# A change to a kernel

A Trainium2 kernel in raw Bass. Each change is traced through the code before it is run; then its result is given, and at the end why.

## The inputs

From the reference program:

~~~python
D_MODEL = 1024
BATCH = 1
SEQ = 256
DEPTH = 2
GRID_W = 64
RMS_EPS = 1e-6
LB_FLOOR = 1e-12
MASK_VALUE = -1e30
A_DK = 128
A_DV = A_DK
A_WIDTH = D_MODEL // 2
A_HEADS = A_WIDTH // A_DK
HGRN_CHUNK = 32
B_DH = 64
B_WIDTH = D_MODEL - A_WIDTH
B_HEADS = B_WIDTH // B_DH
NA_KR = 8
NA_KC = 16
C_CONFIGS = ((128, 1), (512, 4), (2048, 16))
C_GROUPS = len(C_CONFIGS)
C_DH = 64
C_WIDTH = D_MODEL // 2
C_HPG = C_WIDTH // C_DH
ATTN_BLOCK = 128
POOL_WINDOWS = (2, 4, 8, 16)
POOL_CH = D_MODEL - C_WIDTH
POOL_GC = POOL_CH // len(POOL_WINDOWS)
D_FF = ((8 * D_MODEL // 3 + 255) // 256) * 256
FFN_CONV = 3
EVEN_IN = 5 * A_WIDTH + 3 * B_WIDTH
ODD_IN = 3 * C_GROUPS * C_WIDTH + POOL_CH
MIX_W = D_MODEL
N_EVEN = (DEPTH + 1) // 2
N_ODD = DEPTH // 2
kernel_name = 'hybrid_hgrn2_natten_dilated_pool_encoder'
F32 = jnp.float32
_drawn_inputs = setup_inputs
def setup_inputs(seed: int = 0) -> dict:
    key = jax.random.key(seed)
    ks = jax.random.split(key, 20)
    nrm = lambda k, shape, s=1.0: s * jax.random.normal(k, shape, F32)
    return {
        'x': nrm(ks[0], (BATCH, SEQ, D_MODEL)),
        'c': nrm(ks[1], (BATCH, D_MODEL)),
        'ada_w': nrm(ks[2], (DEPTH, D_MODEL, 6 * D_MODEL), 0.5 * D_MODEL ** -0.5),
        'ada_b': nrm(ks[3], (DEPTH, 6 * D_MODEL), 0.02),
        'norm_mix_g': 1.0 + nrm(ks[4], (DEPTH, D_MODEL), 0.1),
        'norm_ffn_g': 1.0 + nrm(ks[5], (DEPTH, D_MODEL), 0.1),
        'even_w_in': nrm(ks[6], (N_EVEN, D_MODEL, EVEN_IN), D_MODEL ** -0.5),
        'even_w_out': nrm(ks[7], (N_EVEN, MIX_W, D_MODEL), MIX_W ** -0.5),
        'hgrn_lb_logits': nrm(ks[8], (N_EVEN, A_WIDTH)),
        'hgrn_norm_g': 1.0 + nrm(ks[9], (N_EVEN, A_DV), 0.1),
        'na_rpb': nrm(ks[10], (N_EVEN, B_HEADS, 2 * NA_KR - 1, 2 * NA_KC - 1), 0.1),
        'odd_w_in': nrm(ks[11], (N_ODD, D_MODEL, ODD_IN), D_MODEL ** -0.5),
        'odd_w_out': nrm(ks[12], (N_ODD, MIX_W, D_MODEL), MIX_W ** -0.5),
        'pool_w': nrm(ks[13], (N_ODD, len(POOL_WINDOWS), POOL_GC, POOL_GC), POOL_GC ** -0.5),
        'pool_scale': 1.0 + nrm(ks[14], (N_ODD, POOL_CH), 0.1),
        'ffn_w_up': nrm(ks[15], (DEPTH, D_MODEL, 2 * D_FF), D_MODEL ** -0.5),
        'ffn_conv_w': nrm(ks[16], (DEPTH, FFN_CONV, D_FF), FFN_CONV ** -0.5),
        'ffn_conv_b': nrm(ks[17], (DEPTH, D_FF), 0.02),
        'ffn_w_down': nrm(ks[18], (DEPTH, D_FF, D_MODEL), D_FF ** -0.5),
        'final_norm_g': 1.0 + nrm(ks[19], (D_MODEL,), 0.1),
    }
def setup_inputs(seed=0):
    import zlib
    import numpy as np
    out = dict(_drawn_inputs(seed))
    spreads = {}
    factors = {'hgrn_norm_g': 3.635, 'na_rpb': 8.0, 'pool_scale': 3.041, 'ffn_conv_b': 8.0}
    for name, (base, spread) in spreads.items():
        noise = np.random.default_rng([zlib.crc32(name.encode()), seed]).standard_normal(out[name].shape)
        drawn = base * np.exp(spread * noise) if base else spread * noise
        out[name] = __import__('jax').numpy.asarray(drawn.astype(out[name].dtype))
    for name, factor in factors.items():
        out[name] = (out[name] * factor).astype(out[name].dtype)
    return out
~~~

## The kernel

This version passes the check below. Parts that the changes do not touch are left out, as marked.

~~~python
from contextlib import ExitStack
from functools import partial
import numpy as np
import concourse.bass as bass
from concourse import mybir
ALU = mybir.AluOpType
ACT = mybir.ActivationFunctionType
AX_X = mybir.AxisListType.X
F32 = mybir.dt.float32
F32R = mybir.dt.float32r
I32 = mybir.dt.int32
P = 128
D = 1024
T = 256
KT = D // P
# ... lines 16 to 19 left out
D_FF = 2816
FT = D_FF // P
GRID_W, NA_KR, NA_KC = 64, 8, 16
NA_HEADS, DH = 8, 64
# ... lines 24 to 27 left out
SCALE = DH ** -0.5
UNIT = 2048
RAW = 4
# ... lines 31 to 36 stand in the diff
HALVED = 4
EVEN = (10, 11, 12, 13, 14, 15, 2, 3, 4, 5, 0, 1, 6, 7, 8, 9)
# ... lines 39 to 42 left out
    return tuple(s for s in (2 * (p - NA_AT), 2 * (p - NA_AT) + 1) if 0 <= s < NA_STEPS)
ODD = (0, 2, 4, 6, 8, 10, 12, 14, 16, 18, 19, 1, 3, 5, 7, 9, 11, 13, 15, 17)
FIRST_HEADS, POOL_UNITS, LAST_SCORES = 9, 11, 17
# ... lines 46 to 51 left out
SB = 64
# ... lines 53 to 55 left out
RES = 4
STRIPS = 4
ROW = T + 2 * T // RES
C_ID, C_MEAN, C_EPS = 0, 128, 256
# ... lines 60 to 67 left out
V_C, V_ADAB = 0, 8
V_NMIX, V_NFFN, V_FIN, V_PSC, V_LB, V_HG, V_CB = 104, 120, 136, 144, 148, 152, 153
V_CW = 197
V_ALL = V_CW + 2 * 3 * FT
NORM_AT = (0, 11, 19, 30)
# ... lines 73 to 83 left out
    half, b = p // 64, p % 64
# ... lines 85 to 96 left out
    first = np.clip(c - NA_KC // 2, 0, GRID_W - NA_KC)
# ... lines 98 to 109 left out
def encoder(nc, x, c, ada_w, ada_b, norm_mix_g, norm_ffn_g, even_w_in, even_w_out, hgrn_lb_logits, hgrn_norm_g,
            na_rpb, odd_w_in, odd_w_out, pool_w, pool_scale, ffn_w_up, ffn_conv_w, ffn_conv_b, ffn_w_down,
            final_norm_g, consts_in, out):
    with ExitStack() as ctx:
        place = [(nc.sbuf_base + 63) // 64 * 64]
        def at(name, shape, dt, offset):
            return nc.alloc_sbuf_tensor_at(name, shape, dt, offset=offset)
# ... lines 117 to 123 left out
        def sem(name):
            return ctx.enter_context(nc.semaphore(name))
        w_raw = sb("w_raw", [P, RAW, UNIT])
        at_w = place[0]
        w_hi = sb("w_hi", [P, SPLIT, UNIT], F32R)
        w_lo = sb("w_lo", [P, SPLIT, UNIT], F32R)
        ada_raw = sb("ada_raw", [P, 2, 1024])
        mod_acc = sb("mod_acc", [P, 4096])
        xT = sb("xT", [P, KT, T])
# ... lines 133 to 136 left out
        mods = sb("mods", [P, 2, 48])
        gain = sb("gain", [P, 4, KT])
        rstd = sb("rstd", [P, T])
# ... lines 140 to 145 left out
        pstat = sb("pstat", [P, 4, 3, 2])
# ... lines 147 to 151 left out
        arena = place[0]
        assert arena + 69 * 1024 <= nc.sbuf_usable_end, (arena, nc.sbuf_usable_end)
        K = 1024
        squared = [at(f"squared{n}", [P, KT, T], F32, arena + first * K) for n, first in enumerate((60, 60, 60, 60))]
# ... lines 156 to 176 left out
        conv = at("conv", [P, 2, T], F32, arena + 44 * K)
        gated = at("gated", [P, 2, T], F32, arena + 46 * K)
        hid = at("hid", [P, 2, T], F32, arena + 48 * K)
        zo = at("zo", [P, N_OI, 512], F32, arena)
# ... lines 181 to 191 left out
        late_raw = at("late_raw", [P, 2, 1024], F32, arena + 52 * K)
        pool_hi = at("pool_hi", [P, KT // 2, T], F32R, arena + 56 * K)
# ... lines 194 to 199 stand in the diff
        big = ctx.enter_context(nc.psum_tensor("big", [P, 4, 512], F32))
        aux = ctx.enter_context(nc.psum_tensor("aux", [P, 2, 512], F32))
        halved_bank = [acc[:, 0], acc[:, 1], big[:, 0], big[:, 1]]
# ... lines 203 to 223 left out
        w_landed = [sem(f"w_landed{i}") for i in range(RAW)]
        s_hi, s_lo, w_used = sem("s_hi"), sem("s_lo"), sem("w_used")
# ... lines 226 to 233 left out
        gain_ready, norm_sq, norm_sum, rstd_ready, norm_mul, h_hi_ready, h_lo_ready = (
            sem("gain_ready"), sem("norm_sq"), sem("norm_sum"), sem("rstd_ready"), sem("norm_mul"), sem("h_hi_ready"),
# ... lines 236 to 241 stand in the diff
            sem("hid_lo_ready"))
# ... lines 243 to 259 left out
        def stream(eng, first, count, unroll, step):
            trips = count // unroll
            if trips > 1:
                with eng.Fori(0, trips) as i:
                    for j in range(unroll):
                        step(i, first + j)
            elif trips == 1:
                for j in range(unroll):
                    step(0, first + j)
            for j in range(trips * unroll, count):
                step(0, first + j)
# ... lines 271 to 281 left out
        def _(sp):
# ... lines 283 to 303 left out
            load_halves(2)
# ... lines 305 to 311 stand in the diff
                    dst = w_raw[:, slot, :].rearrange("p (k n) -> p k n", k=k)
                    for part in (slice(0, k // 2), slice(k // 2, k)):
                        sp.dma_start(dst[:, part, :], src[:, part, :]).then_inc(w_landed[slot], 16)
                else:
                    dst = w_raw[:, slot, :].rearrange("p (k h n) -> p k h n", k=KT, h=2)
                    for h in (0, 1):
                        sp.dma_start(dst[:, :, h, :], src[:, :, h, :]).then_inc(w_landed[slot], 16)
            def columns(w):
                return w.rearrange("(k p) n -> p k n", p=P)
            def project(w, first, count, skip=0):
                stream(sp, first + skip, count - skip, 4,
# ... lines 323 to 330 stand in the diff
                                                             .rearrange("u p k n -> p (u k) n")))
            def rest_tile(tile):
                sp.wait_ge(ada_used, ADA1 + tile - 1)
                k, q, slot = tile % KT, tile // KT, tile % 2
                sp.dma_start(ada_raw[:, slot, :], ada_w[0, k * P:(k + 1) * P, 2048 + q * 1024:3072 + q * 1024]).then_inc(
# ... lines 336 to 460 left out
        def _(act):
            def split_hi(i, n, parts=(0, 1)):
# ... lines 463 to 480 stand in the diff
                    rms_ready, 1)
            def norm(idx, shift):
                for k in range(KT):
                    act.wait_ge(norm_mul, (idx - 1) * KT + k + 1)
                    nc.scalar.activation(h_hi[:, k, :], work[:, k, :], ACT.Identity,
                                         bias=shift[:, k:k + 1]).then_inc(h_hi_ready, 1)
# ... lines 487 to 631 left out
            for b in (0, 1):
                act.wait_ge(gla_mean, b + 1)
                nc.scalar.activation(head_col[:, b, :], aux[:, b, 0:4], ACT.Sqrt,
                                     bias=consts[:, C_EPS:C_EPS + 1]).then_inc(gla_rms, 1)
            for b in (0, 1):
# ... lines 637 to 682 stand in the diff
                    act.wait_ge(turned, STEPS + r + 1)
                    if r >= 2:
                        act.wait_ge(attended, STEPS + r - 1)
                    nc.scalar.activation(cpt[:, r % 2, :], aux[:, r % 2, 0:ROW], ACT.Copy).then_inc(probs_kept, 1)
# ... lines 687 to 700 left out
            def heads_hi(half):
                act.wait_ge(out_placed, STEPS // 2 + 4 * (half + 1))
                nc.scalar.activation(h_hi[:, 2 * half:2 * half + 2, :], work[:, 2 * half:2 * half + 2, :],
                                     ACT.Copy).then_inc(h_hi_ready, 1)
# ... lines 705 to 711 stand in the diff
                        lane = slice(64 * side, 64 * side + 64)
                        for t in range(TT):
                            residue = (2 * t + side + (0 if u < 16 else 1)) % RES
                            ins = nc.scalar.activation(zo[lane, 14 + residue, u % 2 * 256:(u % 2 + 1) * 256],
                                                       acc[lane, p % 2, t * T:(t + 1) * T], ACT.Copy)
                    ins.then_inc(z_evicted, 1)
# ... lines 718 to 724 stand in the diff
                    dilated(s)
                if p == LAST_SCORES:
                    act.wait_ge(pool_mixed, 1)
                    for g in range(4):
                        nc.scalar.activation(work[:, 4 + g, :], big[:, g // 2, (g % 2) * T:(g % 2 + 1) * T], ACT.Copy,
                                             scale=vecs[:, V_PSC + g:V_PSC + g + 1]).then_inc(pool_taken, 1)
# ... lines 731 to 780 left out
        def _(dve):
# ... lines 782 to 786 left out
            def split_lo(i, n, parts=(0, 1), each=1):
                if isinstance(i, int) and n >= UNITS:
# ... lines 789 to 797 stand in the diff
                    before += ADA2 - ADA1 - ADA1_POOL
                dve.wait_ge(landed[slot], (i2 + t2 + 1 - before // 2) * 16)
                sums = mod_acc[:, q * 1024:(q + 1) * 1024]
                if fresh:
                    dve.tensor_scalar(sums, ada_raw[:, slot, :], cact[:, 0:1], None, ALU.mult).then_inc(ada_used, 1)
# ... lines 803 to 808 left out
            def take_mods(e, l, first, count, bank):
# ... lines 810 to 813 left out
                dve.tensor_tensor(by_strip(mods[:].rearrange("p l n -> p (l n)")[:, at:at + count]),
                                  bank[:, P:2 * P].rearrange("p (j r) -> p r j", j=STRIPS)[:, 0:count // STRIPS, :],
                                  by_strip(vecs[:, cols]), ALU.add).then_inc(mod_ready, 1)
                dve.wait_ge(mod_ready, e + 1)
            def make_gain(idx, l, first, v):
                dve.scalar_tensor_tensor(out=gain[:, idx, :], in0=mods[:, l, first:first + KT], scalar=1.0,
                                         in1=vecs[:, v:v + KT], op0=ALU.add, op1=ALU.mult).then_inc(gain_ready, 1)
# ... lines 821 to 833 stand in the diff
                                                 scalar=gain[:, idx, step:step + 1], in1=order(by_token)[1], op0=ALU.mult,
                                                 op1=ALU.mult).then_inc(norm_mul, 1)
                    if step < LAG:
                        continue
                    k = step - LAG
                    dve.wait_ge(h_hi_ready, NORM_AT[idx] + k + 1)
                    dve.scalar_tensor_tensor(out=h_lo[:, k, :], in0=work[:, k, :], scalar=shift[:, k:k + 1],
                                             in1=h_hi[:, k, :].bitcast(F32), op0=ALU.add,
                                             op1=ALU.subtract).then_inc(h_lo_ready, 1)
# ... lines 843 to 1036 left out
            mixed_lo(MIX_AT[0] + 2, slice(0, 2))
            head_scaled(1)
# ... lines 1039 to 1044 stand in the diff
                        k = 2 * (n - first - 1)
                        dve.wait_ge(norm_sq, KT * 2 * l + k + 2)
# ... lines 1047 to 1049 left out
                    for g in (0, 1):
# ... lines 1051 to 1053 left out
                        else:
                            dve.wait_ge(w_used, n + 1)
                        dve.scalar_tensor_tensor(out=xT[:, k, :], in0=acc[:, bank, g * T:(g + 1) * T],
# ... lines 1057 to 1063 stand in the diff
                if j < 24:
# ... lines 1065 to 1072 left out
                else:
# ... lines 1074 to 1081 stand in the diff
                    def step(i, n):
                        u = n - first_up
# ... lines 1084 to 1099 stand in the diff
                        dve.tensor_tensor(hid_lo[:, bass.ds(i * 4 + u, 1), :].rearrange("p u n -> p (u n)"),
                                          hid[:, a, :],
                                          hid_hi[:, bass.ds(i * 4 + u, 1), :].rearrange("p u n -> p (u n)").bitcast(F32),
# ... lines 1103 to 1109 stand in the diff
                    for u in range(N_UP):
# ... lines 1111 to 1119 left out
                if l == 0:
# ... lines 1121 to 1126 stand in the diff
                for k in range(KT):
                    if k < KT - 1:
                        dve.wait_ge(down_summed, 4 * l + k // 2 + 1)
                    else:
                        dve.wait_ge(w_used, first_down + N_DN)
                    summed = acc[:, 0, 0:T] if k == KT - 1 else big[:, k // 2, (k % 2) * T:(k % 2 + 1) * T]
# ... lines 1133 to 1145 stand in the diff
                    dve.wait_ge(turned, STEPS + s - 3)
# ... lines 1147 to 1158 left out
            for p in range(N_OI):
                for s in BESIDE.get(p, ()):
                    dilated(s)
                if p == LAST_SCORES + 1:
# ... lines 1163 to 1169 stand in the diff
                    j += 1
# ... lines 1171 to 1205 left out
        def _(pe):
            def three(dst, w, h, start, stop, swap=False):
                for n, (a, b) in enumerate(((w[0], h[0]), (w[0], h[1]), (w[1], h[0]))):
                    lhsT, rhs = (b, a) if swap else (a, b)
                    ins = pe.matmul(dst, lhsT, rhs, start=start and n == 0, stop=stop and n == 2, skip_group_check=True)
# ... lines 1211 to 1217 stand in the diff
                return h_hi[:, k, :], h_lo[:, k, :]
            def feature_major(n, a, h_from=None, order=range(KT), per=1, beside=()):
                steps = [(k, g) for k in order for g in (0, 1)] if h_from is not None else \
                    [(k, g) for g in (0, 1) for k in range(KT)]
                for count, (k, g) in enumerate(steps):
# ... lines 1223 to 1229 stand in the diff
                        beside[BREAKS[len(beside)].index(count + 1)]()
                ins.then_inc(w_used, 1)
            def token_major(n, a, order=None, beside=()):
                for t in range(TT):
# ... lines 1234 to 1240 stand in the diff
                            beside[BREAKS[len(beside)].index(count)]()
                ins.then_inc(w_used, 1)
            def staggered(k, t):
                return (h_hi[:, k, 64:192], h_lo[:, k, 64:192]) if t == 0 else (wrap_hi[:, k, :], wrap_lo[:, k, :])
            def units(first, start, count, form, freed, freed_base, fresh=2, h_from=None):
                def step(i, n):
                    split_ready(i, 2, n)
                    if not isinstance(i, int) or n - first >= fresh:
                        pe.wait_ge(freed, i * (2 * freed_per) + (freed_base + (n - first) * freed_per - freed_per))
                    form(n, (n - first) % 2, **({"h_from": h_from} if h_from is not None and n == start else {}))
                freed_per = 2 if freed is x_updated else 1
                head = min(count, max(0, first + fresh - start))
                for n in range(start, start + head):
                    step(0, n)
                stream(pe, start + head, count - head, 2, step)
# ... lines 1256 to 1260 left out
            def spread_rstd(idx):
                pe.wait_ge(rstd_ready, idx + 1)
                for t in range(TT):
# ... lines 1264 to 1270 stand in the diff
                        pe.wait_ge(sq_summed, base + ADDED - 1)
                    else:
# ... lines 1273 to 1293 stand in the diff
                ins.then_inc(w_used, 1)
# ... lines 1295 to 1338 left out
            def half_unit(n, part):
                q, k0 = 2 * (n % 2) + part, KT // 2 * (n // 2)
                pe.wait_ge(s_lo, 2 * n + part + 1)
                for k in range(k0, k0 + KT // 2):
                    pe.wait_ge(h_lo_ready, NORM_AT[0] + k + 1)
# ... lines 1344 to 1350 stand in the diff
            normed_x(0, 3)
            pe.wait_ge(cact_ready, 1)
            pe.wait_ge(scale_summed, 1)
            columns_of(KT, range(4), aux[:, 1]).then_inc(scale_gathered, 1)
# ... lines 1355 to 1452 left out
            def part_of(n, u, ks, ready, first=False, last=False):
                split_ready(0, 2, n)
                pe.wait_ge(h_lo_ready, ready)
# ... lines 1456 to 1462 stand in the diff
                    ins.then_inc(w_used, 1)
# ... lines 1464 to 1539 left out
            part_of(EO, 0, (0, 1), MIX_AT[0] + 2)
# ... lines 1541 to 1548 stand in the diff
                    pe.wait_ge(hid_lo_ready, i * 4 + (l * FT + 2 * u + 2))
                    last = isinstance(i, int) and u == N_DN - 1
                    order = [(kk, g) for g in range(KT) for kk in (0, 1)] if last else \
                        [(kk, g) for kk in (0, 1) for g in range(KT)]
                    for kk, g in order:
                        hk = bass.ds(i * 4 + (2 * u + kk), 1)
# ... lines 1555 to 1561 stand in the diff
                            ins.then_inc(down_summed, 1)
                    ins.then_inc(w_used, 1)
# ... lines 1564 to 1574 left out
                down_unit(0, first_down + N_DN - 1)
# ... lines 1576 to 1582 stand in the diff
                    f = g * 4 + h // 2
# ... lines 1584 to 1655 left out
            def beside_unit(p):
                if p == LAST_SCORES:
                    return (pool_mix,)
                if p == LAST_SCORES + 1:
                    return (second_heads, next_scores)
# ... lines 1661 to 1670 stand in the diff
                elif 16 <= u < 18:
# ... lines 1672 to 1678 stand in the diff
                for count, k in enumerate(ks):
# ... lines 1680 to 1686 stand in the diff
            pe.wait_ge(z_evicted, N_EI + N_OI - 1)
# ... lines 1688 to 1759 left out
~~~

## The check

Each version is built for the chip and then run in the instruction-level simulator with its race detector on. The run must end, and the outputs must be finite and agree with the reference within bounds. A version can fail by a data race, a semaphore race, a deadlock, NaN or inf, wrong values, a read of memory that it has not written, or a refusal by the build. The simulator fills memory that was never written with NaN and refuses most reads of bytes that still belong to an earlier tile.

## Change 1, to the kernel above

~~~diff
--- before.py
+++ after.py
@@ -31,6 +31,14 @@
 SPLIT = 2
 EI, EO, UP0, DN0, OI, OO, UP1, DN1, UNITS = (0, 16, 20, 42, 53, 73, 77, 99, 110)
 N_EI, N_EO, N_UP, N_DN, N_OI, N_OO = 16, 4, FT, FT // 2, 20, 4
+WHOLE = (UP0, OI, UP1)
+SPLITS = tuple(n for n in range(UNITS) if n not in WHOLE)
+RAISED = (0, 6, 4, 6)
+RAISED_W = T + 1
+def split_index(n):
+    return n - sum(x < n for x in WHOLE)
+def half_slot(n):
+    return split_index(n) % SPLIT
 ADA1, ADA2, ADA3, ADA4, ADAS = 16, 40, 64, 88, 96
 ADA1_POOL = 20
 EVEN_TILES = (0, 2, 2, 2, 2, 2, 2, 2, 2, 2, 2, 1, 1, 1, 1, 0)
@@ -194,6 +202,8 @@
         pool_lo = at("pool_lo", [P, KT // 2, T], F32R, arena + 52 * K)
         late_home = [ada_raw[:, 0, :], ada_raw[:, 1, :], late_raw[:, 0, :], late_raw[:, 1, :]]
         late_slot = [j % 4 if j < 12 else j % 2 for j in range(24)]
+        raised = at("raised", [P, KT, 264], F32, arena + 32 * K)
+        whole_shift = pstat[:, 0, 0, :]
         fin = work[:, 0:KT // 2, :].rearrange("p k t -> p (k t)").rearrange("p (k f) -> p k f", f=P)
         y_tok = at("y_tok", [P, TT, D], F32, arena + 52 * K)
         acc = ctx.enter_context(nc.psum_tensor("acc", [P, 2, 512], F32))
@@ -236,6 +246,9 @@
             sem("h_lo_ready"))
         rms_ready, gla_rms, rstd_spread = sem("rms_ready"), sem("gla_rms"), sem("rstd_spread")
         sq_added, half_used, sq_summed, fin_ready = sem("sq_added"), sem("half_used"), sem("sq_summed"), sem("fin_ready")
+        raised_early, raised_late, shift_placed = sem("raised_early"), sem("raised_late"), sem("shift_placed")
+        whole_scaled, whole_shifted, whole_ready = sem("whole_scaled"), sem("whole_shifted"), sem("whole_ready")
+        rstd_kept = sem("rstd_kept")
         z_evicted, x_updated, dve_chain = sem("z_evicted"), sem("x_updated"), sem("dve_chain")
         conv_mid, conv_taps, silu_ready, hid_ready, hid_hi_ready, hid_lo_ready = (
             sem("conv_mid"), sem("conv_taps"), sem("silu_ready"), sem("hid_ready"), sem("hid_hi_ready"),
@@ -305,7 +318,10 @@
             load_halves(3)
             def load(i, n, src, halves_of="k"):
                 if not (isinstance(i, int) and 4 * i + n < RAW):
-                    sp.wait_ge(s_lo, i * 8 + 2 * (n - RAW + 1))
+                    if n - RAW in WHOLE:
+                        sp.wait_ge(w_used, n - RAW + 1)
+                    else:
+                        sp.wait_ge(s_lo, i * 8 + 2 * split_index(n - RAW) + 2)
                 slot = n % RAW
                 if halves_of == "k":
                     k = src.shape[1]
@@ -323,8 +339,10 @@
                        lambda i, n: load(i, n, columns(w)[:, :, bass.ds(i * 1024 + (n - first) * 256, 256)]))
             def up(l, first):
                 w = ffn_w_up[l].rearrange("(k p) (h n) -> p k h n", p=P, h=2)
-                stream(sp, first, N_UP, 4,
-                       lambda i, n: load(i, n, w[:, :, :, bass.ds(i * 512 + (n - first) * P, P)], "h"))
+                step = lambda i, n: load(i, n, w[:, :, :, bass.ds(i * 512 + (n - first) * P, P)], "h")
+                for n in range(first, first + RAW + 1):
+                    step(0, n)
+                stream(sp, first + RAW + 1, N_UP - RAW - 1, 4, step)
             def down(l, first):
                 w = ffn_w_down[l].rearrange("(u k p) n -> u p k n", p=P, k=2)
                 stream(sp, first, N_DN, 4, lambda i, n: load(i, n, w[bass.ds(i * 4 + (n - first), 1)]
@@ -463,18 +481,34 @@
                 if isinstance(i, int) and n >= UNITS:
                     return
                 if not isinstance(i, int) or n >= SPLIT:
-                    act.wait_ge(w_used, i * 4 + n - SPLIT + 1)
+                    act.wait_ge(w_used, i * 4 + SPLITS[split_index(n) - SPLIT] + 1)
                 if isinstance(i, int) and n > 0 or not isinstance(i, int):
                     act.wait_ge(w_landed[n % RAW], (i + n // RAW + (1 if n % RAW else 0)) * 32)
                 for half in parts:
                     if isinstance(i, int) and n == 0:
                         act.wait_ge(first_landed[half], 16)
                     part = slice(half * UNIT // 2, (half + 1) * UNIT // 2)
-                    nc.scalar.activation(w_hi[:, n % SPLIT, part], w_raw[:, n % RAW, part], ACT.Copy).then_inc(s_hi, 1)
+                    nc.scalar.activation(w_hi[:, half_slot(n), part], w_raw[:, n % RAW, part], ACT.Copy).then_inc(s_hi, 1)
             def squares(idx, first=0, last=KT):
                 for k in range(first, last):
                     act.wait_ge(x_updated, KT * (idx - 1) + k + 1)
                     nc.scalar.activation(squared[idx - 1][:, k, :], xT[:, k, :], ACT.Square).then_inc(norm_sq, 1)
+            def square(idx, k):
+                act.wait_ge(x_updated, KT * (idx - 1) + k + 1)
+                nc.scalar.activation(squared[idx - 1][:, k, :], xT[:, k, :], ACT.Square).then_inc(norm_sq, 1)
+            def raise_x(idx, k, order=lambda a: (a, a)):
+                act.wait_ge(x_updated, KT * (idx - 1) + k + 1)
+                act.wait_ge(gain_ready, idx + 1)
+                nc.scalar.activation(order(raised[:, k, 0:T])[0], order(xT[:, k, :])[1], ACT.Copy,
+                                     scale=gain[:, idx, k:k + 1]).then_inc(raised_early, 1)
+            def keep_rstd(idx):
+                act.wait_ge(rstd_spread, idx)
+                nc.scalar.activation(rstd[:], aux[:, 0, T:2 * T], ACT.Copy).then_inc(rstd_kept, 1)
+            def whole_shifts(idx, n, scale):
+                act.wait_ge(w_used, n + 1)
+                nc.scalar.activation(whole_shift.unsqueeze(2), big[:, 0:2, T:T + 1], ACT.Copy, scale=scale).then_inc(
+                    whole_shifted, 1)
+                act.wait_ge(whole_shifted, idx)
             def rms(idx):
                 act.wait_ge(norm_sum, idx)
                 nc.scalar.activation(rcol[:, idx, :], aux[:, 0, 0:TT], ACT.Sqrt, bias=consts[:, C_EPS:C_EPS + 1]).then_inc(
@@ -637,46 +671,64 @@
                 act.wait_ge(gla_normed, b + 1)
                 nc.scalar.activation(h_hi[:, 2 * b:2 * b + 2, :], work[:, 2 * b:2 * b + 2, :], ACT.Copy).then_inc(h_hi_ready, 1)
             def out_projection(first, idx):
-                for n in range(first, first + N_EO):
-                    if n < first + N_EO - 1:
-                        split_hi(0, n + SPLIT)
-                    if n < first + N_EO - 1:
-                        k = 2 * (n - first)
-                        act.wait_ge(x_updated, KT * (idx - 1) + k + 2)
-                        nc.scalar.activation(squared[idx - 1][:, k:k + 2, :], xT[:, k:k + 2, :], ACT.Square).then_inc(norm_sq, 2)
-                    else:
-                        squares(idx, KT - 2, KT)
+                for n in range(first, first + N_EO - 1):
+                    split_hi(0, n + SPLIT + (1 if n + SPLIT == first + N_EO else 0))
+                    k = 2 * (n - first)
+                    act.wait_ge(x_updated, KT * (idx - 1) + k + 2)
+                    nc.scalar.activation(squared[idx - 1][:, k:k + 2, :], xT[:, k:k + 2, :], ACT.Square).then_inc(norm_sq, 2)
+                    raise_x(idx, k)
+                    raise_x(idx, k + 1)
+                squares(idx, KT - 2, KT)
+                split_hi(0, first + N_EO + 2)
                 rms(idx)
-                split_hi(0, first + N_EO - 1 + SPLIT)
             def ffn(l, first_up, first_down, idx):
+                keep_rstd(idx)
                 norm(idx, mods[:, l, 24:32])
+                whole_shifts(idx, first_up, 1.0)
+                for g in (0, 1):
+                    act.wait_ge(whole_scaled, 2 * idx - 1 + g)
+                    nc.scalar.activation(big[:, g, 0:T], big[:, g, 0:T], ACT.Identity,
+                                         bias=whole_shift[:, g:g + 1]).then_inc(whole_ready, 1)
+                act.wait_ge(whole_ready, l * 2 + 2)
                 def up_step(i, n):
                     u = n - first_up
                     a = u % 2
                     nu = i * 4 + (l * FT + u)
+                    whole = isinstance(i, int) and u == 0
                     if u % 4 == 0:
                         preload(ACT.Silu)
                     act.wait_ge(w_used, i * 4 + n + 1)
-                    nc.scalar.activation(conv[:, a, :], acc[:, a, 0:T], ACT.Identity,
+                    nc.scalar.activation(conv[:, a, :], big[:, 0, 0:T] if whole else acc[:, a, 0:T], ACT.Identity,
                                          bias=vecs[:, bass.ds(i * 4 + (V_CB + l * FT + u), 1)],
                                          scale=vecs[:, bass.ds(i * 4 + (V_CW + l * 3 * FT + FT + u), 1)]
                                          ).then_inc(conv_mid, 1)
-                    split_hi(i, n + SPLIT, (0,))
+                    if not whole:
+                        split_hi(i, n + SPLIT, (0,))
                     act.wait_ge(conv_taps, nu * 2 + 2)
                     nc.scalar.activation(gated[:, a, :], conv[:, a, :], ACT.Silu).then_inc(silu_ready, 1)
-                    split_hi(i, n + SPLIT, (1,))
+                    if not whole:
+                        split_hi(i, n + SPLIT, (1,))
                     act.wait_ge(hid_ready, nu + 1)
                     nc.scalar.activation(hid_hi[:, bass.ds(i * 4 + u, 1), :].rearrange("p u n -> p (u n)"),
                                          hid[:, a, :], ACT.Copy).then_inc(hid_hi_ready, 1)
-                stream(act, first_up, N_UP, 4, up_step)
+                up_step(0, first_up)
+                stream(act, first_up + 1, N_UP - 1, 4, up_step)
                 preload(ACT.Sqrt)
-                stream(act, first_down, N_DN - (1 if l == 0 else SPLIT), 4, lambda i, n: split_hi(i, n + SPLIT))
+                stream(act, first_down, N_DN - SPLIT, 4, lambda i, n: split_hi(i, n + SPLIT))
+                if l == 0:
+                    split_hi(0, OI + 1)
             out_projection(EO, 1)
             ffn(0, UP0, DN0, 1)
-            squares(2)
+            by_residue_of_token = lambda a: (a.rearrange("p (r b) -> p b r", r=RES), a.rearrange("p (b r) -> p b r", r=RES))
+            for k in range(KT):
+                square(2, k)
+                if k < RAISED[2]:
+                    raise_x(2, k, by_residue_of_token)
             rms(2)
-            split_hi(0, OI + 1)
+            split_hi(0, OI + 2, (0,))
+            keep_rstd(2)
             norm(2, mods[:, 1, 0:8])
+            split_hi(0, OI + 2, (1,))
             by_residue = lambda a: a.rearrange("p (b r) -> p r b", r=RES)
             def dil_copy(r):
                 if 0 <= r < STEPS:
@@ -705,7 +757,14 @@
             def odd_step(p):
                 n, u, bank = OI + p, ODD[p], acc[:, p % 2, :]
                 act.wait_ge(w_used, n + 1)
-                if u < 14:
+                if p == 0:
+                    whole_shifts(2, OI, SCALE)
+                    for g in (0, 1):
+                        act.wait_ge(whole_scaled, 3 + g)
+                        ins = nc.scalar.activation(zo[:, u, g * T:(g + 1) * T], big[:, g, 0:T], ACT.Identity,
+                                                   bias=whole_shift[:, g:g + 1])
+                    ins.then_inc(z_evicted, 1)
+                elif u < 14:
                     nc.scalar.activation(zo[:, u, :], bank, ACT.Copy, scale=SCALE if u < 6 else 1.0).then_inc(z_evicted, 1)
                 elif u < 18:
                     for side in (0, 1):
@@ -718,7 +777,7 @@
                 else:
                     nc.scalar.activation(zo[:, u, :].rearrange("p (g b r) -> p g r b", g=2, r=RES),
                                          bank.rearrange("p (g r b) -> p g r b", g=2, r=RES), ACT.Copy).then_inc(z_evicted, 1)
-                if p < N_OI - 1:
+                if 0 < p < N_OI - 1:
                     split_hi(0, n + SPLIT)
             for p in range(N_OI):
                 for s in BESIDE.get(p, ()):
@@ -789,9 +848,9 @@
                     return
                 for half in parts:
                     part = slice(half * UNIT // 2, (half + 1) * UNIT // 2)
-                    dve.wait_ge(s_hi, i * 8 + 2 * n + half + 1)
-                    dve.tensor_tensor(w_lo[:, n % SPLIT, part], w_raw[:, n % RAW, part],
-                                      w_hi[:, n % SPLIT, part].bitcast(F32), ALU.subtract).then_inc(s_lo, each)
+                    dve.wait_ge(s_hi, i * 8 + 2 * split_index(n) + half + 1)
+                    dve.tensor_tensor(w_lo[:, half_slot(n), part], w_raw[:, n % RAW, part],
+                                      w_hi[:, half_slot(n), part].bitcast(F32), ALU.subtract).then_inc(s_lo, each)
             def add_tile(k, q, slot, i2, t2, landed=ada_landed, before=ADA1, apart=0, fresh=False):
                 dve.wait_ge(ada_used, i2 * 2 + 2 * t2 + slot - apart)
                 if before == ADA1 and t2 >= ADA2 // 2:
@@ -821,13 +880,27 @@
             def reciprocal_rms(idx):
                 dve.wait_ge(rms_ready, idx + 1)
                 dve.reciprocal(rcol[:, idx, :], rcol[:, idx, :]).then_inc(rstd_ready, 1)
-                if idx:
-                    dve.wait_ge(rstd_spread, idx)
+            def place_shift(shift):
+                dve.tensor_copy(raised[:, :, T:T + 1], shift.unsqueeze(2)).then_inc(shift_placed, 1)
+            def raise_x(idx, order=lambda a: (a, a)):
+                for k in range(RAISED[idx], KT):
+                    dve.wait_ge(x_updated, KT * (idx - 1) + k + 1)
+                    dve.tensor_scalar(order(raised[:, k, 0:T])[0], order(xT[:, k, :])[1], gain[:, idx, k:k + 1], None,
+                                      ALU.mult).then_inc(raised_late, 1)
+            def scale_whole(idx, n, scale, order=lambda a: (a, a)):
+                dve.wait_ge(w_used, n + 1)
+                dve.wait_ge(whole_shifted, idx)
+                for g in (0, 1):
+                    to = order(big[:, g, 0:T])[0]
+                    dve.scalar_tensor_tensor(out=to, in0=to, scalar=scale, in1=order(rstd[:])[1], op0=ALU.mult,
+                                             op1=ALU.mult).then_inc(whole_scaled, 1)
             LAG = 2
-            def norm(idx, shift, order=lambda a: (a, a)):
+            def norm(idx, shift, order=lambda a: (a, a), meanwhile=lambda: None):
                 reciprocal_rms(idx)
+                meanwhile()
+                dve.wait_ge(rstd_kept, idx)
                 dve.wait_ge(gain_ready, idx + 1)
-                by_token = aux[:, 0, T:2 * T]
+                by_token = rstd[:]
                 for step in range(KT + LAG):
                     if step < KT:
                         dve.scalar_tensor_tensor(out=order(work[:, step, :])[0], in0=order(xT[:, step, :])[1],
@@ -1039,6 +1112,7 @@
             mixed_lo(MIX_AT[0] + 3, slice(2, 4))
             def out_projection(l, first):
                 sq = squared[2 * l]
+                place_shift(mods[:, l, 24:32])
                 for n in range(first, first + N_EO):
                     last = n == first + N_EO - 1
                     if n >= first + 2:
@@ -1057,7 +1131,9 @@
                                                  scalar=mods[:, l, 16 + k:17 + k], in1=xT[:, k, :], op0=ALU.mult,
                                                  op1=ALU.add).then_inc(x_updated, 1)
                     if not last:
-                        split_lo(0, n + SPLIT)
+                        split_lo(0, n + SPLIT + (1 if n + SPLIT == first + N_EO else 0))
+                raise_x(2 * l + 1)
+                split_lo(0, first + N_EO + 2, (0,))
             def late_tile(j):
                 k, q = (j // 3, j % 3) if j < 24 else (j - 24, 3)
                 dve.wait_ge(ada_used, ADA3 + j - (0 if j > 24 else 1))
@@ -1074,8 +1150,8 @@
                     ins = dve.scalar_tensor_tensor(out=sums, in0=home, scalar=cact[:, k:k + 1], in1=sums, op0=ALU.mult, op1=ALU.add)
                 ins.then_inc(ada_used, 1)
             def ffn(l, first_up, first_down, idx):
-                norm(idx, mods[:, l, 24:32])
-                split_lo(0, first_up + 1)
+                norm(idx, mods[:, l, 24:32], meanwhile=lambda: split_lo(0, first_up + 2, (1,)))
+                scale_whole(idx, first_up, 1.0)
                 if l == 0:
                     dve.wait_ge(acc_zeroed, 1)
                 def up_step(adding):
@@ -1084,16 +1160,20 @@
                         a = u % 2
                         nu = i * 4 + (l * FT + u)
                         tap = lambda j: vecs[:, bass.ds(i * 4 + (V_CW + l * 3 * FT + j * FT + u), 1)]
+                        whole = isinstance(i, int) and u == 0
+                        gate, value = (big[:, 0, 0:T], big[:, 1, 0:T]) if whole else (acc[:, a, 0:T], acc[:, a, T:2 * T])
                         dve.wait_ge(conv_mid, nu + 1)
-                        dve.scalar_tensor_tensor(out=conv[:, a, 1:T], in0=acc[:, a, 0:T - 1], scalar=tap(0),
+                        dve.scalar_tensor_tensor(out=conv[:, a, 1:T], in0=gate[:, 0:T - 1], scalar=tap(0),
                                                  in1=conv[:, a, 1:T], op0=ALU.mult, op1=ALU.add).then_inc(conv_taps, 1)
                         dve.wait_ge(conv_taps, nu * 2 + 1)
-                        dve.scalar_tensor_tensor(out=conv[:, a, 0:T - 1], in0=acc[:, a, 1:T], scalar=tap(2),
+                        dve.scalar_tensor_tensor(out=conv[:, a, 0:T - 1], in0=gate[:, 1:T], scalar=tap(2),
                                                  in1=conv[:, a, 0:T - 1], op0=ALU.mult, op1=ALU.add).then_inc(conv_taps, 1)
-                        split_lo(i, n + SPLIT, (0,), each=1)
+                        if not whole:
+                            split_lo(i, n + SPLIT, (0,), each=1)
                         dve.wait_ge(silu_ready, nu + 1)
-                        dve.tensor_tensor(hid[:, a, :], gated[:, a, :], acc[:, a, T:2 * T], ALU.mult).then_inc(hid_ready, 1)
-                        split_lo(i, n + SPLIT, (1,), each=1)
+                        dve.tensor_tensor(hid[:, a, :], gated[:, a, :], value, ALU.mult).then_inc(hid_ready, 1)
+                        if not whole:
+                            split_lo(i, n + SPLIT, (1,), each=1)
                         if adding:
                             add_tile(i * 2 + u // 2, u % 2, u % 2, i * 2, ADA2 // 2 + u // 2, apart=1)
                         dve.wait_ge(hid_hi_ready, nu + 1)
@@ -1103,7 +1183,8 @@
                                           ALU.subtract).then_inc(hid_lo_ready, 1)
                     return step
                 if l == 0:
-                    stream(dve, first_up, 16, 4, up_step(True))
+                    up_step(True)(0, first_up)
+                    stream(dve, first_up + 1, 15, 4, up_step(True))
                     for n in range(first_up + 16, first_up + N_UP):
                         up_step(False)(0, n)
                 else:
@@ -1121,6 +1202,7 @@
                     keep_mods(2, aux[:, 1])
                     take_mods(2, 0, 40, 24, aux[:, 1])
                     make_gain(2, 1, 8, V_NMIX + KT)
+                    place_shift(mods[:, 1, 0:8])
                 else:
                     keep_mods(4, aux[:, 1])
                     take_mods(4, 1, 40, 8, aux[:, 1])
@@ -1133,13 +1215,14 @@
                     dve.scalar_tensor_tensor(out=xT[:, k, :], in0=summed,
                                              scalar=mods[:, l, 40 + k:41 + k], in1=xT[:, k, :], op0=ALU.mult,
                                              op1=ALU.add).then_inc(x_updated, 1)
-                if l == 0:
-                    split_lo(0, OI)
             out_projection(0, EO)
             ffn(0, UP0, DN0, 1)
-            norm(2, mods[:, 1, 0:8], order=lambda a: (a.rearrange("p (r b) -> p b r", r=RES),
-                                                      a.rearrange("p (b r) -> p b r", r=RES)))
-            split_lo(0, OI + 1)
+            by_residue = lambda a: (a.rearrange("p (r b) -> p b r", r=RES), a.rearrange("p (b r) -> p b r", r=RES))
+            raise_x(2, by_residue)
+            split_lo(0, OI + 1, (0,))
+            norm(2, mods[:, 1, 0:8], by_residue, lambda: split_lo(0, OI + 1, (1,)))
+            split_lo(0, OI + 2)
+            scale_whole(2, OI, SCALE, by_residue)
             def dil_shifted(s):
                 dve.wait_ge(scored, STEPS + s + 1)
                 if s >= 4:
@@ -1163,7 +1246,7 @@
                     dil_shifted(8)
                     dil_scaled(7)
                     dil_shifted(9)
-                if p < FIRST_HEADS:
+                if 0 < p < FIRST_HEADS:
                     split_lo(0, OI + p + SPLIT)
                 for _ in range(LATE_TILES[p]):
                     late_tile(j)
@@ -1211,7 +1294,7 @@
                 return ins
             BREAKS = ((), (8,), (5, 10))
             def split_ready(i, per, n):
-                pe.wait_ge(s_lo, i * (2 * per) + 2 * n + 2)
+                pe.wait_ge(s_lo, i * (2 * per) + 2 * split_index(n) + 2)
             def h_of(n, k):
                 if isinstance(n, int) and OO <= n < OO + N_OO and k >= KT // 2:
                     return pool_hi[:, k - KT // 2, :], pool_lo[:, k - KT // 2, :]
@@ -1223,7 +1306,7 @@
                     if h_from is not None and count % (2 * per) == 0:
                         pe.wait_ge(h_lo_ready, h_from + count // (2 * per) + 1)
                     cols = slice(k * 256 + g * P, k * 256 + (g + 1) * P)
-                    ins = three(acc[:, a, g * T:(g + 1) * T], (w_hi[:, n % SPLIT, cols], w_lo[:, n % SPLIT, cols]),
+                    ins = three(acc[:, a, g * T:(g + 1) * T], (w_hi[:, half_slot(n), cols], w_lo[:, half_slot(n), cols]),
                                 h_of(n, k), count == 0 if h_from is not None else k == 0,
                                 count >= len(steps) - 2 if h_from is not None else k == KT - 1)
                     if count + 1 in BREAKS[len(beside)]:
@@ -1234,7 +1317,7 @@
                     for k in range(KT):
                         cols = slice(k * 256, (k + 1) * 256)
                         hk = order(k, t) if order else (h_hi[:, k, t * P:(t + 1) * P], h_lo[:, k, t * P:(t + 1) * P])
-                        ins = three(acc[:, a, t * T:(t + 1) * T], (w_hi[:, n % SPLIT, cols], w_lo[:, n % SPLIT, cols]),
+                        ins = three(acc[:, a, t * T:(t + 1) * T], (w_hi[:, half_slot(n), cols], w_lo[:, half_slot(n), cols]),
                                     hk, k == 0, k == KT - 1, swap=True)
                         count = t * KT + k + 1
                         if count in BREAKS[len(beside)]:
@@ -1264,7 +1347,7 @@
                     ins = pe.matmul(aux[:, 0, T + t * P:T + (t + 1) * P], rcol[:, idx, t:t + 1].to_broadcast([P, P]), ident,
                                     start=t == 0, stop=True, skip_group_check=True)
                 ins.then_inc(rstd_spread, 1)
-            def norm_sum_down(idx, base):
+            def norm_mean_down(idx, base):
                 rest = list(range(ADDED, KT))
                 for n, k in enumerate(rest[:-1] + [0] + rest[-1:]):
                     if k == 0:
@@ -1273,21 +1356,38 @@
                         pe.wait_ge(norm_sq, KT * (idx - 1) + k + 1)
                     ins = token_sum(idx, k, n == 0, n == len(rest))
                 ins.then_inc(norm_sum, 1)
-                spread_rstd(idx)
-            def norm_sum_of_sums(idx, l):
+            def whole_unit(idx, n, means):
+                pe.wait_ge(w_landed[n % RAW], (n // RAW + (1 if n % RAW else 0)) * 32)
+                pe.wait_ge(shift_placed, idx)
+                if idx == 2:
+                    pe.wait_ge(x_updated, KT + 4)
+                for k in range(KT):
+                    if k < RAISED[idx]:
+                        pe.wait_ge(raised_early, sum(RAISED[1:idx]) + k + 1)
+                    else:
+                        pe.wait_ge(raised_late, sum(KT - r for r in RAISED[1:idx]) + k - RAISED[idx] + 1)
+                    for g in (0, 1):
+                        if (k, g) == (1, 0):
+                            means()
+                        if (k, g) == (2, 1):
+                            spread_rstd(idx)
+                        cols = slice(k * 256 + g * P, k * 256 + (g + 1) * P)
+                        ins = pe.matmul(big[:, g, 0:RAISED_W], w_raw[:, n % RAW, cols], raised[:, k, 0:RAISED_W],
+                                        start=k == 0, stop=k == KT - 1, skip_group_check=True)
+                ins.then_inc(w_used, 1)
+            def norm_mean_of_sums(idx, l):
                 pe.wait_ge(sq_added, 2 * l + 2)
                 for n, k in enumerate((0, 1, KT - 2, KT - 1)):
                     pe.wait_ge(norm_sq, KT * (idx - 1) + k + 1)
                     ins = token_sum(idx, k, n == 0, n == 3)
                 ins.then_inc(norm_sum, 1)
-                spread_rstd(idx)
             def last_of(n, a):
                 for g in (0, 1):
                     if g:
                         pe.wait_ge(x_updated, (KT if n < OO else 3 * KT) - 2)
                     for k in range(KT):
                         cols = slice(k * 256 + g * P, k * 256 + (g + 1) * P)
-                        ins = three(acc[:, (a + g) % 2, g * T:(g + 1) * T], (w_hi[:, n % SPLIT, cols], w_lo[:, n % SPLIT, cols]),
+                        ins = three(acc[:, (a + g) % 2, g * T:(g + 1) * T], (w_hi[:, half_slot(n), cols], w_lo[:, half_slot(n), cols]),
                                     h_of(n, k), k == 0, k == KT - 1)
                     if g == 0:
                         ins.then_inc(half_used, 1)
@@ -1344,7 +1444,7 @@
                     for g in (0, 1):
                         at0 = part * UNIT // 2 + (k - k0) * 256 + g * P
                         cols = slice(at0, at0 + P)
-                        ins = three(halved_bank[q][:, g * T:(g + 1) * T], (w_hi[:, n % SPLIT, cols], w_lo[:, n % SPLIT, cols]),
+                        ins = three(halved_bank[q][:, g * T:(g + 1) * T], (w_hi[:, half_slot(n), cols], w_lo[:, half_slot(n), cols]),
                                     (h_hi[:, k, :], h_lo[:, k, :]), k == 0 and g == 0, k == KT - 1)
                 if part:
                     ins.then_inc(w_used, 1)
@@ -1456,7 +1556,7 @@
                 for count, k in enumerate(ks):
                     for g in (0, 1):
                         cols = slice(k * 256 + g * P, k * 256 + (g + 1) * P)
-                        ins = three(acc[:, u, g * T:(g + 1) * T], (w_hi[:, n % SPLIT, cols], w_lo[:, n % SPLIT, cols]),
+                        ins = three(acc[:, u, g * T:(g + 1) * T], (w_hi[:, half_slot(n), cols], w_lo[:, half_slot(n), cols]),
                                     (h_hi[:, k, :], h_lo[:, k, :]), first and count == 0 and g == 0,
                                     last and count == len(ks) - 1)
                 if last:
@@ -1541,8 +1641,8 @@
             part_of(EO, 0, (2, 3), MIX_AT[0] + 3, last=True)
             part_of(EO + 1, 1, (0, 1, 2, 3), MIX_AT[0] + 3, last=True)
             def ffn(l, first_up, first_down, idx):
-                norm_sum_of_sums(idx, l)
-                units(first_up, first_up, N_UP, feature_major, hid_ready, l * FT, h_from=NORM_AT[idx])
+                whole_unit(idx, first_up, partial(norm_mean_of_sums, idx, l))
+                units(first_up, first_up + 1, N_UP - 1, feature_major, hid_ready, l * FT, fresh=3, h_from=NORM_AT[idx])
                 def down_unit(i, n):
                     split_ready(i, 2, n)
                     u = n - first_down
@@ -1555,7 +1655,7 @@
                         hh = [a[:, hk, :].rearrange("p u n -> p (u n)") for a in (hid_hi, hid_lo)]
                         cols = slice(kk * D + g * P, kk * D + (g + 1) * P)
                         ins = three(acc[:, 0, 0:T] if g == KT - 1 else big[:, g // 2, (g % 2) * T:(g % 2 + 1) * T],
-                                    (w_hi[:, n % SPLIT, cols], w_lo[:, n % SPLIT, cols]), hh,
+                                    (w_hi[:, half_slot(n), cols], w_lo[:, half_slot(n), cols]), hh,
                                     isinstance(i, int) and u == 0 and kk == 0 and (g % 2 == 0 or g == KT - 1),
                                     last and kk == 1)
                         if last and kk and g in (1, 3, 5, 6):
@@ -1576,7 +1676,7 @@
             for u in (2, 3):
                 units(EO, EO + u, 1, feature_major if u == 2 else last_of, x_updated, 0)
             ffn(0, UP0, DN0, 1)
-            norm_sum_down(2, 0)
+            whole_unit(2, OI, partial(norm_mean_down, 2, 0))
             def dil_scores(h, t):
                 lanes = (slice(0, DH), slice(DH, 2 * DH))
                 def rows(lane, first, g, tok0, tokens):
@@ -1661,10 +1761,10 @@
                 if p == LAST_SCORES + 2:
                     return (last_of_first_heads, third_scores)
                 return tuple(partial(dilated, s) for s in BESIDE.get(p, ()))
-            for p, u in enumerate(ODD):
+            for p, u in list(enumerate(ODD))[1:]:
                 n = OI + p
                 split_ready(0, 2, n)
-                if p >= 2:
+                if p >= 3:
                     pe.wait_ge(z_evicted, N_EI + p - 1)
                 if 12 <= u < 16:
                     token_major(n, p % 2, beside=beside_unit(p))
@@ -1672,7 +1772,7 @@
                     pe.wait_ge(wrapped, 4)
                     token_major(n, p % 2, staggered, beside=beside_unit(p))
                 else:
-                    feature_major(n, p % 2, NORM_AT[2] if p == 0 else None, beside=beside_unit(p))
+                    feature_major(n, p % 2, NORM_AT[2] if p == 1 else None, beside=beside_unit(p))
             def odd_part(u, ks, first=False, last=False):
                 n = OO + u
                 split_ready(0, 2, n)
@@ -1680,7 +1780,7 @@
                     pe.wait_ge(h_lo_ready, MIX_AT[1] + (1 if k >= KT // 2 else 2 + k // 2))
                     for g in (0, 1):
                         cols = slice(k * 256 + g * P, k * 256 + (g + 1) * P)
-                        ins = three(acc[:, u, g * T:(g + 1) * T], (w_hi[:, n % SPLIT, cols], w_lo[:, n % SPLIT, cols]),
+                        ins = three(acc[:, u, g * T:(g + 1) * T], (w_hi[:, half_slot(n), cols], w_lo[:, half_slot(n), cols]),
                                     h_of(n, k), first and count == 0 and g == 0, last and count == len(ks) - 1)
                 if last:
                     ins.then_inc(w_used, 1)
~~~

### Trace

1. Hunks in order.
- Constants: `WHOLE` = (20, 53, 77), `SPLITS`, `RAISED`, `split_index`, `half_slot`.
- Buffers: `raised` [P, 8, 264] at arena+32K; `whole_shift` aliases `pstat[:, 0, 0, :]`. Seven semaphores.
- SP: `load` waits `w_used` for whole units; `up` peels RAW+1 units.
- ACT: `split_hi` renumbered; new `raise_x`, `keep_rstd`, `whole_shifts`; changed `out_projection`, `ffn`, odd start.
- DVE: `split_lo` renumbered; `place_shift`, `raise_x`, `scale_whole`; `norm` reads `rstd`; first up unit peeled.
- PE: `whole_unit` into `big[:, 0:2]`; `units(..., fresh=3)`; odd loop from p=1.

2. Weight slots. Unit 21 has index 20, half slot 0; the previous owner is `SPLITS[18]` = 18, and ACT waits `w_used` ≥ 19. Unit 22: `SPLITS[19]` = 19, wait 20. Unit 23, first up-loop trip: index 22, `SPLITS[20]` = 21, wait 22. Later trips add 4 per 4 units and cross no whole unit. Unit 54: index 52, `SPLITS[50]` = 51, wait 52. Unit 55 waits 53, unit 56 waits 55, unit 80 waits 79. Each wait covers the previous owner of the half slot.

3. Does every split unit get split once? EO units 16, 17, 18 split 18, 19, 21; then 22; the up loop from u=1 starts at 23. After layer 0's down loop of 9 (units 44 to 52) come 54 and 55, then p=1 gives 56. ACT and DVE use the same order, with 22, 54 and 55 cut into halves. The second layer gives 75, 76, 78, 79, then 80. `s_hi` and `s_lo` counts match two per split unit.

4. Raw slot reuse. Whole units are read by PE from `w_raw`, so the load at n+4 must wait for PE. `up` peels n=20..24; n=24 gives `w_used` ≥ 21. The stream at 25 starts with n-RAW=21, index 20, wait 42, right. For OI, unit 57 must be loaded with an integer trip; if it were inside a `Fori`, base n=53 would miss the whole test. The OI load lines are left out. The columns follow the permutation `ODD`, which an affine loop cannot walk, so nothing printed supports that failure.

5. `whole_unit` landing. n=20: slot 0, 5*32, units 4 to 20 being five loads beside unit 0's separate semaphore. n=53: 14*32; n=77: 20*32. The load into the same slot is gated by `w_used`, so the counts cannot be filled early.

6. Raised counts. idx 1: early 1..6, late 1..2. idx 2, `RAISED[2]` = 4: early 7..10, late 3..6. idx 3: early 11..16, late 7..8. `shift_placed` is raised once per idx before its wait. ACT waits `gain_ready` idx+1, and ACT's other use shows the same index.

7. Where does `raised` lie? 32K to 40K+256 bytes. `zo` takes 0..40K, so units 16 to 19 share it. They are written only after p=0, which waits `w_used` ≥ 54, so PE has finished reading `raised`. Before idx 3 the attention results precede `out_projection`. `hid_hi` and `hid_lo` offsets are left out; two 22K tiles ending at `conv` (44K) would put the last down unit's chunks 20 and 21 in 20..22K and 42..44K, clear of `raised`. `place_shift(mods[:, 1, 0:8])` in layer 0 stands after `keep_mods`, whose PE gather is in left-out lines; the last down unit is issued apart after them. No overlap with it can be shown.

8. PSUM. For idx 2, `big[:, 0:2]` still holds down sums for k=0..3; `x_updated` ≥ KT+4 = 12 means those four were consumed. For idx 1 and 3 the earlier `big` users are mostly unseen and feed the projections already finished. Output is 257 fp32, 1028 bytes, inside a bank; fp32 operands come from SBUF. The means and the rstd spread go to `aux`, another bank; the Trainium skill states clearing is per bank, so the open sums survive.

9. Evacuation order. ACT reads column T of both banks after `w_used`, raising `whole_shifted`; DVE waits it before scaling. ACT's bias pass on bank g waits `whole_scaled` 2*idx-1+g: 1, 2; then 3, 4 in the odd step; then 5, 6. DVE may scale bank 1 while ACT works bank 0, different banks. ACT waits `whole_ready` before conv; DVE's taps wait `conv_mid`, so both biased halves are complete. Down unit 0 overwrites `big` after `hid_lo_ready` ≥ l*FT+2, past that read.

10. Values. Scaling x by gain, multiplying by W, then by rstd, then adding W·shift equals the normalised projection. In OI, u=0 < 6 takes SCALE, applied both in `whole_shifts` and `scale_whole`. Residue order: `raised` is written in (r b), and `scale_whole` pairs that view with `rstd` in (b r), so tokens agree.

11. `acc` banks. `fresh=3`: units first+1 (bank 1) and first+2 (bank 0) do not wait; the normalised input they use already implies every `x_updated`. Unit first+3 waits `hid_ready` ≥ l*FT+2, which is u=1's release of bank 1. OI p=3 waits N_EI+2, p=0 and p=1 evicted. Right.

12. Could the new waits form a cycle? PE needs raised k=0,1, then means, then `rstd_ready` at (2, 1). DVE finishes its raises and half a split, then the reciprocal. ACT finishes its raises, squares, rms, then `keep_rstd`. `split_hi(22)` needs unit 19, already finished; `split_hi(55, (0,))` needs unit 52, finished. DVE's second half of 55 waits for ACT after `norm`, which needs only `norm_mul`. No cycle.

13. `rstd` moved out of `aux`: DVE waits `rstd_kept` idx, raised at idx 1, 2, 3. The DVE add loop peeled by one: u=4, i=0 gives k=2, t2=22, the same tile as before.

14. Weighing. No printed line fails. The riskiest access is PE writing `big` for OI while down sums drain, closed by `pe.wait_ge(x_updated, KT + 4)`. Residual risk is unseen overlap at arena+32K and the unseen OI load. A pass is expected.

Verdict before the run: it passes the check (chance of passing: 75 in 100).

### Result

The version passed the check. It also gave the right result on a Trainium2 chip.

## Why change 1 passed

A near version failed with a data race:

~~~text
PsumBankConflict: PSUM bank conflict (core 0): DVE READ(aux) and the earlier Activation READ(aux) both use PSUM bank 6, partitions 0-31, and nothing orders them: the earlier instruction is Activation instruction #179 and engine DVE is only synchronized with Activation instructions through #178.
Prior Instruction I-1218 : ACT Activation wait:S[rstd_spread]>=1 out=[dt.float32@rstd_61_set:[[256, 128], [1, 256]]] in=[dt.float32@aux_set+256:[[1024, 128], [1, 256]], 0, 1, 0] func=ActivationFunctionType.Copy  update:S[rstd_kept]++1
[cut]
~~~

From that version to this one (the hunks that bear on the fault; 5 others are left out):

~~~diff
--- before.py
+++ after.py
@@ -502,7 +502,7 @@
                 nc.scalar.activation(order(raised[:, k, 0:T])[0], order(xT[:, k, :])[1], ACT.Copy,
                                      scale=gain[:, idx, k:k + 1]).then_inc(raised_early, 1)
-            def keep_rstd(idx, order=lambda a: (a, a)):
+            def keep_rstd(idx):
                 act.wait_ge(rstd_spread, idx)
-                nc.scalar.activation(order(rstd[:])[0], order(aux[:, 0, T:2 * T])[1], ACT.Copy).then_inc(rstd_kept, 1)
+                nc.scalar.activation(rstd[:], aux[:, 0, T:2 * T], ACT.Copy).then_inc(rstd_kept, 1)
             def whole_shifts(idx, n, scale):
                 act.wait_ge(w_used, n + 1)
@@ -887,18 +888,18 @@
                     dve.tensor_scalar(order(raised[:, k, 0:T])[0], order(xT[:, k, :])[1], gain[:, idx, k:k + 1], None,
                                       ALU.mult).then_inc(raised_late, 1)
-            def scale_whole(idx, n, scale):
+            def scale_whole(idx, n, scale, order=lambda a: (a, a)):
                 dve.wait_ge(w_used, n + 1)
-                dve.wait_ge(rstd_kept, idx)
+                dve.wait_ge(whole_shifted, idx)
                 for g in (0, 1):
-                    ins = dve.scalar_tensor_tensor(out=big[:, g, 0:T], in0=big[:, g, 0:T], scalar=scale, in1=rstd[:],
-                                                   op0=ALU.mult, op1=ALU.mult)
-                ins.then_inc(whole_scaled, 1)
+                    to = order(big[:, g, 0:T])[0]
+                    dve.scalar_tensor_tensor(out=to, in0=to, scalar=scale, in1=order(rstd[:])[1], op0=ALU.mult,
+                                             op1=ALU.mult).then_inc(whole_scaled, 1)
             LAG = 2
             def norm(idx, shift, order=lambda a: (a, a), meanwhile=lambda: None):
                 reciprocal_rms(idx)
                 meanwhile()
-                dve.wait_ge(rstd_spread, idx)
+                dve.wait_ge(rstd_kept, idx)
                 dve.wait_ge(gain_ready, idx + 1)
-                by_token = aux[:, 0, T:2 * T]
+                by_token = rstd[:]
                 for step in range(KT + LAG):
                     if step < KT:
~~~

The place that broke in the near version is bank 6, `aux`, holding the spread rstd. `keep_rstd` makes ACT copy `aux[:, 0, T:2 * T]` into `rstd`, and DVE's `norm` needs the same values.

In the near version both sides waited for PE's spread and neither for the other's read: ACT on `rstd_spread`, and DVE on `dve.wait_ge(rstd_spread, idx)`, then reading `by_token = aux[:, 0, T:2 * T]`. The message names ACT's copy (wait `rstd_spread`>=1, update `rstd_kept`) and a DVE read of `aux`, with DVE synchronized only through #178, one short of the copy, #179. DVE's instruction is not printed; likely it is the first product in `norm`.

Two reads suffice. The rule is in the message, and the Trainium skill's PSUM page says the same of the chip: ScalarE-read with VectorE-read on one bank and quadrant raises the collision.

Here `dve.wait_ge(rstd_kept, idx)` orders DVE behind the copy, and `by_token = rstd[:]` moves its read to SBUF. The printed lines of the kernel before the change show no ACT copy of that spread; DVE read it in `norm`.

The same hunk replaces `rstd_kept` with `whole_shifted` in `scale_whole`, so DVE does not touch `big` while `whole_shifts` reads column T. What that earlier wait would have caused is not shown.

The trace in hindsight. The forecast was right. Step 13 holds the deciding line, "DVE waits `rstd_kept` idx", but gives it one sentence and does not say that two reads of one PSUM bank collide. Step 9 closes the matching risk on `big`, with `whole_scaled` at 1 and 2, 3 and 4, 5 and 6. Step 14 ranked the write of `big` over down sums as riskiest instead.

Step 6 cites another ACT use of `gain_ready` that no printed line shows; the other printed wait at idx+1 is DVE's, in `norm`. The index itself is right. Steps 4 (the OI load), 7 (`hid_hi` and `hid_lo` offsets, `place_shift` beside the last down unit) and 8 (earlier users of `big`) rested on left-out lines. The pass settles those doubts for the simulator, and the right chip result agrees.

To carry over. When a change adds a second engine's read of a PSUM bank, check that one reader waits on the other's completion and not only on the writer, since ScalarE and VectorE reads of one bank and quadrant collide.
